# A change to a kernel

A Trainium2 kernel in Tile. Each change is traced through the code before it is run; then its result is given, and at the end why.

## The reference

~~~python
import jax, jax.numpy as jnp
from jax import lax
import numpy as np
D_MODEL = 1024
BATCH = 1
SEQ = 2048
DEPTH = 2
CHUNK = 64
PLE_DIM = 256
N_A = DEPTH // 2
N_B = DEPTH - N_A
POOL_WINDOWS = (2, 4, 8, 16)
N_POOL_GROUPS = len(POOL_WINDOWS)
POOL_GROUP_DIM = D_MODEL // N_POOL_GROUPS
POOL_WMAX = max(POOL_WINDOWS)
SB_HEADS = 16
SB_HEAD_DIM = D_MODEL // SB_HEADS
SB_SCALE = SB_HEAD_DIM ** -0.5
Q_BLOCK = 128
EPS = 1e-6
kernel_name = "yoco_pool_stickbreaking_hybrid"
def rms_norm(x, g):
    xf = x.astype(jnp.float32)
    y = xf * lax.rsqrt(jnp.mean(xf * xf, axis=-1, keepdims=True) + EPS)
    return (y * g.astype(jnp.float32)).astype(x.dtype)
def pool_mixer(h, w_in, w_group, scale, w_out):
    B, S, _ = h.shape
    u, z = jnp.split(h @ w_in, 2, axis=-1)
    u = u.reshape(B, S, N_POOL_GROUPS, POOL_GROUP_DIM)
    uf = u.astype(jnp.float32)
    cs = jnp.cumsum(uf, axis=1)
    cs_ext = jnp.pad(cs, ((0, 0), (POOL_WMAX, 0), (0, 0), (0, 0)))
    pos1 = jnp.arange(1, S + 1)
    means = []
    for g, w in enumerate(POOL_WINDOWS):
        lo = cs_ext[:, POOL_WMAX - w: POOL_WMAX - w + S, g]
        cnt = jnp.minimum(pos1, w).astype(jnp.float32)[None, :, None]
        means.append((cs[:, :, g] - lo) / cnt)
    pooled = (jnp.stack(means, axis=2) - uf).astype(h.dtype)
    mixed = jnp.einsum('bsgc,gcd->bsgd', pooled, w_group).reshape(B, S, D_MODEL) * scale
    return (mixed * jax.nn.silu(z)) @ w_out
def split_heads(t):
    B, S, _ = t.shape
    return t.reshape(B, S, SB_HEADS, SB_HEAD_DIM).transpose(0, 2, 1, 3)
def stick_breaking_attention(q, k, v):
    S = q.shape[2]
    outs = []
    for blk in range(S // Q_BLOCK):
        t0 = blk * Q_BLOCK
        L = t0 + Q_BLOCK
        logits = jnp.einsum('bhtd,bhsd->bhts', q[:, :, t0:L], k[:, :, :L]).astype(jnp.float32) * SB_SCALE
        t_idx = t0 + jnp.arange(Q_BLOCK)[:, None]
        s_idx = jnp.arange(L)[None, :]
        mask = s_idx < t_idx
        log_keep = jnp.where(mask, jax.nn.log_sigmoid(-logits), 0.0)
        later = lax.cumsum(log_keep, axis=log_keep.ndim - 1, reverse=True) - log_keep
        log_a = jax.nn.log_sigmoid(logits) + later
        a = jnp.where(mask, jnp.exp(log_a), 0.0)
        outs.append(jnp.einsum('bhts,bhsd->bhtd', a.astype(v.dtype), v[:, :, :L]))
    return jnp.concatenate(outs, axis=2)
def setup_inputs(seed: int = 0) -> dict:
    key = jax.random.key(seed)
    ks = jax.random.split(key, 20)
    D, C = D_MODEL, POOL_GROUP_DIM
    f32 = jnp.float32
    def nrm(k, shape, fan_in, gain=1.0):
        return jax.random.normal(k, shape, f32) * (gain * fan_in ** -0.5)
    def gain(k, shape):
        return 1.0 + 0.05 * jax.random.normal(k, shape, f32)
    return {
        "x": jax.random.normal(ks[0], (BATCH, SEQ, D), f32),
        "p": jax.random.normal(ks[1], (DEPTH, BATCH, SEQ, PLE_DIM), f32),
        "a_norm": gain(ks[2], (N_A, D)),
        "a_w_in": nrm(ks[3], (N_A, D, 2 * D), D),
        "a_w_group": nrm(ks[4], (N_A, N_POOL_GROUPS, C, C), C),
        "a_scale": gain(ks[5], (N_A, D)),
        "a_w_out": nrm(ks[6], (N_A, D, D), D, 0.5),
        "kv_norm": gain(ks[7], (D,)),
        "w_kv": nrm(ks[8], (D, 2 * D), D),
        "k_norm": gain(ks[9], (SB_HEAD_DIM,)),
        "b_norm": gain(ks[10], (N_B, D)),
        "b_w_in": nrm(ks[11], (N_B, D, 2 * D), D),
        "b_q_norm": gain(ks[12], (N_B, SB_HEAD_DIM)),
        "b_w_out": nrm(ks[13], (N_B, D, D), D, 0.5),
        "ple_w": nrm(ks[14], (DEPTH, PLE_DIM, D), PLE_DIM, 0.5),
        "ple_gate_w": nrm(ks[15], (DEPTH, D, D), D),
    }
def reference(x, p, a_norm, a_w_in, a_w_group, a_scale, a_w_out, kv_norm, w_kv, k_norm,
              b_norm, b_w_in, b_q_norm, b_w_out, ple_w, ple_gate_w):
    B, S, _ = x.shape
    k_sh = v_sh = None
    for i in range(DEPTH):
        if i < N_A:
            h = rms_norm(x, a_norm[i])
            x = x + pool_mixer(h, a_w_in[i], a_w_group[i], a_scale[i], a_w_out[i])
        else:
            j = i - N_A
            if j == 0:
                kv_in = rms_norm(x, kv_norm)
                k_all, v_all = jnp.split(kv_in @ w_kv, 2, axis=-1)
                k_sh = rms_norm(split_heads(k_all), k_norm)
                v_sh = split_heads(v_all)
            h = rms_norm(x, b_norm[j])
            q, z = jnp.split(h @ b_w_in[j], 2, axis=-1)
            q = rms_norm(split_heads(q), b_q_norm[j])
            o = stick_breaking_attention(q, k_sh, v_sh)
            o = o.transpose(0, 2, 1, 3).reshape(B, S, D_MODEL)
            x = x + (o * jax.nn.silu(z)) @ b_w_out[j]
        x = x + (p[i] @ ple_w[i]) * jax.nn.sigmoid(x @ ple_gate_w[i])
    return x
_drawn_inputs = setup_inputs
def setup_inputs(seed=0):
    import zlib
    import numpy as np
    out = dict(_drawn_inputs(seed))
    spreads = {}
    factors = {'a_norm': 3.169,
     'a_scale': 4.426,
     'kv_norm': 6.002,
     'k_norm': 8.0,
     'b_norm': 5.954,
     'b_q_norm': 8.0}
    for name, (base, spread) in spreads.items():
        noise = np.random.default_rng([zlib.crc32(name.encode()), seed]).standard_normal(out[name].shape)
        drawn = base * np.exp(spread * noise) if base else spread * noise
        out[name] = __import__('jax').numpy.asarray(drawn.astype(out[name].dtype))
    for name, factor in factors.items():
        out[name] = (out[name] * factor).astype(out[name].dtype)
    return out
~~~

## The kernel

This version passes the check below. Parts that the changes do not touch are left out, as marked.

~~~python
from contextlib import ExitStack
import concourse.bass as bass
import concourse.tile as tile
from concourse import mybir
from concourse._compat import with_exitstack
from concourse.masks import make_identity
F32 = mybir.dt.float32
F32R = mybir.dt.float32r
AF = mybir.ActivationFunctionType
ALU = mybir.AluOpType
AX = mybir.AxisListType
P = 128
D = 1024
S = 2048
KT = D // P
NH = 16
HD = 64
PLE = 256
W5 = 512
NSUB = S // W5
EPS = 1e-6
WIN = (2, 4, 8, 16)
HALO = 16
# ... lines 24 to 26 left out
def trunk_kernel(ctx, tc, x, p, a_norm, a_w_in, a_w_group, a_scale, a_w_out, kv_norm, w_kv,
                 k_norm, b_norm, b_w_in, b_q_norm, b_w_out, ple_w, ple_gate_w, out):
    nc = tc.nc
    V, A, G, T = nc.vector, nc.scalar, nc.gpsimd, nc.tensor
# ... lines 31 to 45 left out
    g_s, g_b, g_kv = (gains[:, i * KT : (i + 1) * KT] for i in range(3))
    gqk = cp.tile([P, 1], F32, name="gqk")
    qscale = cp.tile([P, NSUB * 4, NH], F32, name="qscale")
    r2all = cp.tile([P, NSUB, 4], F32, name="r2all")
    r2s = [r2all[:, s, :] for s in range(NSUB)]
    x2d = [[dram.tile([P, W5], F32, name=f"x2d{s}_{o}") for o in range(KT)] for s in range(NSUB)]
    x2p = [[dram.tile([P, 2, W5], F32, name=f"x2p{s}_{o}") for o in range(KT)] for s in range(NSUB)]
    zd = [[dram.tile([P, W5], F32, name=f"zd{s}_{o}") for o in range(KT)] for s in range(NSUB)]
    qd = [[dram.tile([P, 2, W5], F32, name=f"qd{s}_{m}") for m in range(NH // 2)] for s in range(NSUB)]
    kd = [[dram.tile([P, 2, W5], F32, name=f"kd{s}_{m}") for m in range(NH // 2)] for s in range(NSUB)]
    vd = [[dram.tile([8, P, 4, P], F32, name=f"vd{s}_{b}") for b in range(2)] for s in range(NSUB)]
    ve = [[dram.tile([4, W5], F32, name=f"ve{s}_{b}") for b in range(2)] for s in range(NSUB)]
# ... lines 58 to 61 left out
    wtd = {(kind, t, k): dram.tile([P, W5], F32, name=f"wt_{kind}{t}_{k}")
           for kind in "qkv" for t in (1, 2, 3, 4) for k in range(4)}
    def rsqrt_mean(out_ap, ss, n, pool, tag):
        w = ss.shape[-1]
        ms = pool.tile([P, w], F32, tag=tag + "ms", name="ms")
        G.tensor_scalar(out=ms, in0=ss, scalar1=1.0 / n, scalar2=EPS, op0=ALU.mult, op1=ALU.add)
# ... lines 68 to 70 left out
    def load_w(pools, src, kts, c0, n, gain=None, kept=None, stay=lambda ins: ins):
# ... lines 72 to 75 left out
        for k0 in range(0, kts, kk):
# ... lines 77 to 84 left out
            if gain is None:
# ... lines 86 to 88 left out
            else:
                for j in range(kk):
                    g = gain[:, k0 + j : k0 + j + 1]
                    A.activation(out=pr[:, 0, j], in_=raw[:, j], func=AF.Identity, scale=g)
                    V.scalar_tensor_tensor(out=pr[:, 1, j], in0=raw[:, j], scalar=g, in1=f(pr[:, 0, j]),
                                           op0=ALU.mult, op1=ALU.subtract)
            if kept is not None:
                d = split_once[kept, c0, k0] = dram.tile([P, 2, kk, n], F32, name=f"{kept}_{c0}_{k0}")
                nc.sync.dma_start(out=d, in_=f(pr))
        return units
    def load_block(pools, src, base, gain, kind, block):
        wpairs = pools
        units = []
        for k in range(4):
# ... lines 103 to 106 left out
            if block in (1, 2, 3, 4):
                nc.sync.dma_start(out=raw, in_=wtd[kind, block, k])
# ... lines 109 to 112 left out
            else:
                row, half = {"11": (0, 0), "21": (4, 0), "22": (4, 1)}[block]
                col = base + (half ^ (kind == "v")) * W5
                nc.sync.dma_start(out=raw, in_=src[(row + k) * P : (row + k + 1) * P, col : col + W5])
                g = gain[:, row + k : row + k + 1]
                A.activation(out=pr[:, 0, 0], in_=raw, func=AF.Identity, scale=g)
                V.scalar_tensor_tensor(out=pr[:, 1, 0], in0=raw, scalar=g, in1=f(pr[:, 0, 0]),
                                       op0=ALU.mult, op1=ALU.subtract)
# ... lines 121 to 124 left out
    def product(pss_, units, acts, c0s, order=None, beside=(), begin=True, end=True):
# ... lines 126 to 134 left out
        for _ in beside:
            pass
    io = ctx.enter_context(tc.tile_pool(name="io", bufs=10))
# ... lines 138 to 140 left out
    def pair(nm):
        return act.tile([P, 2, W5], F32R, tag="act", name=nm)
    def load_q(c, h):
        qa = io.tile([P, W5], F32R, tag="io", name="qa")
        qb = io.tile([P, W5], F32R, tag="io", name="qb")
        rows = qd[c][h // 2][h % 2 * HD : (h % 2 + 1) * HD]
        for l in range(2):
            nc.sync.dma_start(out=f(qa)[l * HD : (l + 1) * HD], in_=rows[:, l])
            nc.sync.dma_start(out=f(qb)[(1 - l) * HD : (2 - l) * HD], in_=rows[:, l])
        return qa, qb
    def load_k(kc, h):
        kk = io.tile([P, W5], F32R, tag="io", name="kk")
        rows = kd[kc][h // 2][h % 2 * HD : (h % 2 + 1) * HD]
        for l in range(2):
            nc.sync.dma_start(out=f(kk)[l * HD : (l + 1) * HD], in_=rows[:, l])
        return kk
# ... lines 157 to 164 left out
            nc.sync.dma_start(out=f(pr), in_=u)
            units.append(pr)
        return units
    early = {"v": [], "s": []}
    with ExitStack() as st:
        wpair = st.enter_context(tc.tile_pool(name="wpair", bufs=6))
        wp = (wpair, wboth)
        t2 = st.enter_context(tc.tile_pool(name="t2", bufs=2))
        psd = st.enter_context(tc.tile_pool(name="psd", bufs=4, space=bass.MemoryType.PSUM))
        pst = st.enter_context(tc.tile_pool(name="pst", bufs=2, space=bass.MemoryType.PSUM))
        def dense():
            state["d"] += 1
            return (psd if state["d"] % 3 else psboth).tile([P, W5], F32, tag="psd", name="psd")
# ... lines 178 to 184 stand in the diff
            V.memset(halo[o][0], 0.0)
        def bcast(r, nm, rb=None):
            ps = turned()
            for j in range(4):
                ins = T.transpose(ps[:, j, :], r[:, j : j + 1].to_broadcast([P, P]), ident)
                if j == 0:
                    tc.keep_in_program_order(ins)
            if rb is None:
                rb = t2.tile([P, W5], F32, tag="rb", name="rb" + nm, bufs=1)
            A.copy(out=rb, in_=ps.rearrange("q j t -> q (j t)"))
            return rb
        def split(pr, src, lo):
            A.copy(out=pr[:, 0], in_=src)
            lo.tensor_tensor(out=pr[:, 1], in0=src, in1=f(pr[:, 0]), op=ALU.subtract)
        late = []
        def settle():
            while late:
                late.pop(0)()
        chunk = [{"zs": {}, "m": {}, "fold": {}} for _ in range(NSUB)]
        def load_x(s, q):
            xs = chunk[s].setdefault("xs", [])
            xs.append([])
            for jp in range(2):
# ... lines 208 to 211 left out
                if s:
                    tc.keep_in_program_order(ins)
                xs[q].append(xin)
        def prep(s):
            stay = (lambda ins: ins) if s else tc.keep_in_program_order
            xs, col = chunk[s]["xs"], chunk[s].setdefault("x", [])
            parts = t2.tile([P, 4, 4], F32, tag="parts", name="parts")
            def squares(q):
                for j in range(4):
                    stay(A.activation(out=tmp("junk")[:, 0 : 2 * P], in_=xs[q][j // 2][:, j % 2, :], func=AF.Square,
                                      accum_out=parts[:, q, j : j + 1]))
            def norm():
                r = t2.tile([P, 4], F32, tag="rx", name="rx")
                s2 = t2.tile([P, 2, 4], F32, tag="s2x", name="s2x")
                ss = t2.tile([P, 4], F32, tag="ssx", name="ssx")
                V.tensor_tensor(out=s2, in0=parts[:, 0:2], in1=parts[:, 2:4], op=ALU.add)
                V.tensor_tensor(out=ss, in0=s2[:, 0], in1=s2[:, 1], op=ALU.add)
                rsqrt_mean(r, ss, D, t2, "x")
                chunk[s]["r"] = r
# ... lines 231 to 252 left out
        def load_first(g):
            srcr = a_w_in[0].rearrange("(k q) n -> q k n", q=P)
            wz0["c0"] = D + g * 256
            for q in range(4):
                load_x(0, q)
                raw = (t2.tile([P, 2, 256], F32, tag="t4", name="wraw", bufs=3) if q < 3
# ... lines 259 to 261 left out
        def first_weights(q):
# ... lines 263 to 265 left out
            for j in range(2):
                ga = g_a[:, 2 * q + j : 2 * q + j + 1]
                tc.keep_in_program_order(
                    A.activation(out=pr[:, 0, j], in_=raw[:, j], func=AF.Identity, scale=ga))
                V.scalar_tensor_tensor(out=pr[:, 1, j], in0=raw[:, j], scalar=ga, in1=f(pr[:, 0, j]),
                                       op0=ALU.mult, op1=ALU.subtract)
# ... lines 272 to 275 left out
            late.append(store)
        def first_beside():
            raws, wg = chunk[0]["fold"].pop(3)
# ... lines 279 to 281 left out
            def behind():
                for kt in range(KT):
                    next(lead, None)
                    if kt == 4:
                        wg.extend(load_w(wp, a_w_group[0, 3], 2, 0, 256, stay=tc.keep_in_program_order))
# ... lines 287 to 305 left out
        def fold(g, raws, wg):
            units = chunk[0].setdefault("wu", {})[g] = []
# ... lines 308 to 316 left out
            def mapped(i):
# ... lines 318 to 328 left out
                for e in range(2):
                    ga = g_a[:, 2 * i + e : 2 * i + e + 1]
                    A.activation(out=pr[:, 0, e], in_=ps[:, e * 256 : (e + 1) * 256], func=AF.Identity, scale=ga)
                    V.scalar_tensor_tensor(out=pr[:, 1, e], in0=ps[:, e * 256 : (e + 1) * 256], scalar=ga,
                                           in1=f(pr[:, 0, e]), op0=ALU.mult, op1=ALU.subtract)
                units.append(pr)
                d = split_once["wi", g * 256, 2 * i] = dram.tile([P, 2, 2, 256], F32, name=f"wu_{g}_{i}")
# ... lines 336 to 342 left out
        def run_z(s, g, wz):
            ck = chunk[s]
# ... lines 345 to 349 left out
            else:
                beside = fold(g, *ck["fold"].pop(g))
# ... lines 352 to 357 left out
            for k in range(2):
                zr, sg = tmp("zr"), tmp("sg")
                V.tensor_tensor(out=zr, in0=pss2[k], in1=ck["rb"], op=ALU.mult)
                A.activation(out=sg, in_=zr, func=AF.Sigmoid)
                G.tensor_tensor(out=zr, in0=zr, in1=sg, op=ALU.mult)
                zs.append(zr)
            ck["zs"][g] = zs
        def run_u(s, g, wu):
            ck, win = chunk[s], WIN[g]
            pss2 = [dense(), dense()]
            product(pss2, wu or ck["wu"].pop(g), ck["x"], (0, P))
            for k in range(2):
                o = 2 * g + k
                ub = t2.tile([P, HALO + W5], F32, tag="ub", name="ub", bufs=2)
                G.tensor_copy(out=ub[:, 0:HALO], in_=halo[o][s % 2])
                V.tensor_tensor(out=ub[:, HALO:], in0=pss2[k], in1=ck["rb"], op=ALU.mult)
                G.tensor_copy(out=halo[o][(s + 1) % 2], in_=ub[:, W5 : W5 + HALO])
                cur, lo, sh = ub, 0, 1
                while sh < win:
                    nx = t2.tile([P, HALO + W5], F32, tag="us", name="us", bufs=2)
# ... lines 378 to 381 left out
                po = tmp("po")
                V.scalar_tensor_tensor(out=po, in0=cur[:, HALO:], scalar=1.0 / win, in1=ub[:, HALO:],
                                       op0=ALU.mult, op1=ALU.subtract)
                if s == 0:
                    t0 = t2.tile([P, HALO], F32, tag="t0", name="t0")
                    V.tensor_tensor(out=t0, in0=cur[:, HALO : 2 * HALO], in1=rcnt[:, g], op=ALU.mult)
                    V.tensor_tensor(out=po[:, 0:HALO], in0=t0, in1=ub[:, HALO : 2 * HALO], op=ALU.subtract)
                V.scalar_tensor_tensor(out=po, in0=po, scalar=g_s[:, o : o + 1], in1=ck["zs"][g][k],
                                       op0=ALU.mult, op1=ALU.mult)
                pr = ck["m"][o] = pair("mp")
                if g:
                    late.append(lambda pr=pr, po=po: split(pr, po, G))
                else:
                    split(pr, po, V)
        def whole(prs, nm, place=None):
            ts = []
            for pr in prs:
                ts.append((place or tmp)(nm))
                G.tensor_tensor(out=ts[-1], in0=f(pr[:, 0]), in1=f(pr[:, 1]), op=ALU.add)
            return ts
        def run_o(s, b, wo):
            ck = chunk[s]
            ts = whole(ck["x"][2 * b : 2 * b + 2], "ta")
            pss2 = [dense(), dense()]
            if b < 2:
# ... lines 407 to 410 left out
                for (pss2, wo, ts), b in ((ck.pop("o"), 0), ((pss2, wo, ts), 1)):
# ... lines 412 to 416 left out
        def residual(s, ts, pss2):
            ck = chunk[s]
# ... lines 419 to 424 left out
        def fetch_p(s):
            chunk[s]["pin"] = pin = [io.tile([P, 2, PLE], F32, tag="io", name="pin") for _ in range(2)]
# ... lines 427 to 429 left out
        def load_p(s):
            pin, col = chunk[s].pop("pin"), []
# ... lines 432 to 438 left out
            chunk[s]["p"] = col
        def run_g(s, b, wg, wl):
            ck = chunk[s]
# ... lines 442 to 445 left out
            def turning():
                for kt in range(KT):
                    if kt in (3, 6) and s % 2 == 0:
                        next(chunk[s]["nxt"], None)
# ... lines 450 to 452 left out
            sgs = [tmp("sg2"), tmp("sg2")]
            for k in range(2):
                A.activation(out=sgs[k], in_=pss2[k], func=AF.Sigmoid)
            for k in range(2):
                V.tensor_tensor(out=sgs[k], in0=pls[k], in1=sgs[k], op=ALU.mult)
# ... lines 458 to 464 left out
            for k in range(2):
                o, t = 2 * b + k, ts[k]
                sq = tmp("sq")
                A.activation(out=sq, in_=t, func=AF.Square)
                if o:
                    na = t2.tile([P, W5], F32, tag="acc", name="acc")
                    G.tensor_tensor(out=na, in0=ck["acc"], in1=sq, op=ALU.add)
                    sq = na
                ck["acc"] = sq
        def norm2(s):
            ck = chunk[s]
            if "r2" not in ck:
                ps = turned()
                for j in range(4):
                    T.matmul(ps[:, 0, j : j + 1], ck["acc"][:, j * P : (j + 1) * P], ones, start=True, stop=True)
                ss = t2.tile([P, 4], F32, tag="ssx", name="ss2")
                A.copy(out=ss, in_=ps[:, 0, 0:4])
                rsqrt_mean(r2s[s], ss, D, t2, "x")
                ck["r2"] = r2s[s]
        def rj(s, j):
            return chunk[s]["r2"][:, j : j + 1]
        def out_tile(kind, s, b, j):
            if kind == "v" and s == NSUB - 1 and b:
# ... lines 488 to 494 stand in the diff
            todo.append((clock[0] + k, fn))
        def tick():
            clock[0] += 1
            for item in [t for t in todo if t[0] <= clock[0]]:
                todo.remove(item)
                item[1]()
            if lag and lag[0][0] <= clock[0]:
                lag.pop(0)[1]()
        def load_left(e, name, ks):
            cp_ = couple[e // 2]
            for k in ks:
                pr = pair(name)
                src = x2p[e + 1][4 + k] if name == "a22" else x2p[e][k + (4 if name == "a12" else 0)]
# ... lines 508 to 532 left out
        def run_block(e, kind, block, ws):
            cp_ = couple[e // 2]
            left = cp_[{"11": "a11", "21": "a12", 2: "s2", 1: "s1", "22": "s4", 3: "s3", 4: "a22"}[block]]
            begin = block in ("11", 2, 1, 3)
            banks, sums, nexts = (cp_[n].setdefault(kind, {}) for n in ("banks", "sums", "next"))
            for i in range(4):
# ... lines 539 to 546 left out
                if block in ("11", 1):
                    if i % 2 == 0:
                        cp_["pair", kind, block] = f(pair("sum"))
                    (sums if block == "11" else nexts)[i] = cp_["pair", kind, block][:, i % 2]
                first, second = int(kind == "v"), int(kind != "v")
                if block == "11":
                    A.copy(out=sums[i], in_=ps)
                elif block == 2:
                    V.tensor_tensor(out=sums[i], in0=ps, in1=sums[i], op=ALU.add)
                elif block == 1:
                    V.tensor_tensor(out=nexts[i], in0=ps, in1=sums[i], op=ALU.add)
                elif block == "21":
                    final(kind, e, first, i, ps, None)
                elif block == "22":
                    final(kind, e, second, i, ps, sums[i])
                elif block == 3:
                    final(kind, e + 1, second, i, ps, nexts[i])
                else:
                    final(kind, e + 1, first, i, ps, sums[i])
                if kind != "q" and block in (3, 4) and i % 2 and "nxt" in chunk[e + 1]:
                    next(chunk[e + 1]["nxt"], None)
                tick()
        def final(kind, s, b, j, ps, more):
            t = out_tile(kind, s, b, j)
            r2 = r2s[s][:, j : j + 1]
            if kind == "v":
                if more is None:
                    A.activation(out=t, in_=ps, func=AF.Identity, scale=r2)
                else:
                    V.tensor_tensor(out=t, in0=ps, in1=more, op=ALU.add)
                    A.activation(out=t, in_=t, func=AF.Identity, scale=r2)
                later(1, lambda: values(s, b, j, t))
                return
            if more is None:
                A.copy(out=t, in_=ps)
            else:
                V.tensor_tensor(out=t, in0=ps, in1=more, op=ALU.add)
            keyed(s, kind, b, j, t, r2)
        def values(s, b, j, vr):
            last = s == NSUB - 1 and b
            queue = nc.sync if last else nc.scalar
            vrs, parts = chunk[s].setdefault(("vr", b), {}), chunk[s].setdefault(("vs", b), {})
            vr8 = vr.rearrange("q (h d) -> q h d", d=HD)
# ... lines 590 to 597 stand in the diff
                for lo, hi in ((0, 112), (112, P - 1)):
                    stay(queue.dma_start(out=vs[lo + 1 : hi + 1], in_=vr[lo:hi]))
            def first(j, stay=lambda ins: ins):
                vs = parts[j]
                if j:
                    stay(queue.dma_start(out=vs[0:1], in_=vrs[j - 1][P - 1 : P]))
                elif s:
                    stay(queue.dma_start(out=vs[0:1], in_=ve[s - 1][b][3:4]))
                else:
                    V.memset(vs[0:1], 0.0)
            if last:
                early["s"].append((j, lambda: (rows(tc.keep_in_program_order), first(j, tc.keep_in_program_order))))
                early["v"].append((j, lambda: differences(s, b, j, vr8, vs.rearrange("q (h d) -> q h d", d=HD))))
                return
            rows()
            for i in (j, j + 1):
                if i in parts and (not i or i - 1 in vrs):
                    first(i)
                    both = [a[i].rearrange("q (h d) -> q h d", d=HD) for a in (vrs, parts)]
                    late.append(lambda i=i, both=both: differences(s, b, i, *both))
            while len(late) > 2:
                late.pop(0)()
        def differences(s, b, j, vr, vs):
            if s == NSUB - 1 and b:
                stay = tc.keep_in_program_order
                vv = pair("vv").rearrange("q e (g n) -> q (e g) n", n=2 * HD).rearrange("q h (e d) -> q h e d", d=HD)
            else:
                stay = lambda ins: ins
                vv = t2.tile([P, 8, 2, HD], F32R, tag="t4", name="vv", bufs=3)
            stay(G.tensor_tensor(out=vs, in0=vs, in1=vr, op=ALU.subtract))
            stay(A.copy(out=vv[:, :, 0, :], in_=vs))
            stay(V.tensor_tensor(out=vv[:, :, 1, :], in0=vs, in1=f(vv[:, :, 0, :]), op=ALU.subtract))
            stay(nc.sync.dma_start(
# ... lines 631 to 641 stand in the diff
                                op0=ALU.mult, op1=ALU.mult)
# ... lines 643 to 656 stand in the diff
            if j % 2 == 0:
                return
            def finish(m):
                pt = turned()
                for i in range(4):
                    ins = T.transpose(
                        pt[:, i, :],
                        rows[j - 1 + i % 2][:, 2 * (m + i // 2) : 2 * (m + i // 2) + 2, :].rearrange("q h d -> q (h d)"),
                        ident)
                    if i == 0:
                        tc.keep_in_program_order(ins)
                pt = pt.rearrange("q j t -> q (j t)")
                hl = t2.tile([P, 2, W5], F32R, tag="t4", name="hl", bufs=3)
                if kind == "k":
                    split(hl, pt, V)
                else:
                    A.activation(out=hl[:, 0], in_=pt, func=AF.Identity, scale=gqk)
                    V.scalar_tensor_tensor(out=hl[:, 1], in0=pt, scalar=gqk, in1=f(hl[:, 0]),
                                           op0=ALU.mult, op1=ALU.subtract)
                dst = kd if kind == "k" else qd
                for e in range(2):
                    nc.sync.dma_start(out=dst[s][4 * b + m + e][:, :, (j - 1) * P : (j + 1) * P],
                                      in_=f(hl)[:, :, e * 2 * P : (e + 1) * 2 * P])
            for m in (0, 2):
                lag.append((clock[0] + 2, lambda m=m: finish(m)))
        def turn_rows(dst, rows):
            n = rows.shape[0]
            pt = turned()
            T.transpose(pt[:, 0, :n], rows, ident[:n, :n])
            return A.copy(out=dst, in_=pt[:, 0, :n])
        def load_gains(vs, dst):
            rows = t2.tile([len(vs) * KT, P], F32, tag="grow", name="grow", bufs=1)
            for i, v in enumerate(vs):
                (nc.scalar if state["first"] else nc.sync).dma_start(
                    out=rows[i * KT : (i + 1) * KT], in_=v.rearrange("(k q) -> k q", q=P))
            return turn_rows(dst, rows)
        def load_head_gains():
            rows = t2.tile([2, P], F32, tag="hrow", name="hrow", bufs=1)
            for i, v in enumerate((k_norm, b_q_norm[0])):
                for e in range(2):
                    nc.sync.dma_start(out=rows[i : i + 1, e * HD : (e + 1) * HD], in_=v.rearrange("(o d) -> o d", o=1))
            gs = t2.tile([P, 2], F32, tag="gs", name="gs", bufs=1)
            turn_rows(gs, rows)
            V.scalar_tensor_tensor(out=gqk, in0=gs[:, 1:2], scalar=HD ** -0.5, in1=gs[:, 0:1],
                                   op0=ALU.mult, op1=ALU.mult)
        steps = []
        for s in range(NSUB):
            for g in (3, 2, 1, 0):
                def load(g=g, s=s, z=0):
                    if not s and z and g < 3:
                        chunk[0]["fold"][g] = load_fold(g)
                    if not s and not z:
                        return (None,)
                    return (load_w(wp, a_w_in[0], KT, z * D + g * 256, 256, g_a, "wi"),)
                steps.append((lambda load=load: load(z=1), lambda *w, s=s, g=g: run_z(s, g, *w)))
                steps.append((load, lambda *w, s=s, g=g: run_u(s, g, *w)))
            for b in range(4):
                steps.append((lambda b=b: (load_w(wp, a_w_out[0], KT, b * 256, 256),),
                              lambda *w, s=s, b=b: run_o(s, b, *w)))
            for b in range(4):
                steps.append((lambda b=b: (load_w(wp, ple_gate_w[0], KT, b * 256, 256),
                                           load_w(wp, ple_w[0], 2, b * 256, 256)),
                              lambda *w, s=s, b=b: run_g(s, b, *w)))
            if s % 2 == 0:
                continue
            for blocks in (("11", "21"), (2,), (1, "22"), (3, 4)):
                for kind, wsrc, base, gain in (("q", b_w_in[0], 0, g_b), ("k", w_kv, 0, g_kv), ("v", w_kv, D, g_kv)):
                    for block in blocks:
                        def load(wsrc=wsrc, base=base, gain=gain, kind=kind, block=block):
                            return (load_block(wp, wsrc, base, gain, kind, block),)
                        steps.append((load, lambda *w, e=s - 1, kind=kind, block=block: run_block(e, kind, block, *w)))
        def combine(kind, src, base, gain, k):
            half = []
            for row in (k, 4 + k):
                raw = f(t2.tile([P, 2, W5], F32R, tag="t4", name="craw", bufs=3))
                nc.sync.dma_start(out=raw.rearrange("q e n -> q (e n)"), in_=src[row * P : (row + 1) * P, base : base + D])
                g = gain[:, row : row + 1]
                A.activation(out=raw, in_=raw, func=AF.Identity, scale=g)
                half.append(raw)
            (b11, b12), (b21, b22) = ((h[:, kind == "v"], h[:, kind != "v"]) for h in half)
            t3, t2_ = tmp("ct3"), tmp("ct2")
            G.tensor_tensor(out=t3, in0=b22, in1=b12, op=ALU.subtract)
            G.tensor_tensor(out=b12, in0=b12, in1=b11, op=ALU.subtract)
# ... lines 740 to 743 left out
        def keep(src, kts, k0, o, dst, gain=None):
            raw = io.tile([P, kts, P], F32, tag="io", name="kraw")
            nc.sync.dma_start(out=raw, in_=src.rearrange("(k q) n -> q k n", q=P)[:, k0 : k0 + kts, o * P : (o + 1) * P])
            pr = t2.tile([P, 2, kts, P], F32R, tag="t4", name="kpair", bufs=3)
            if gain is None:
                split(pr, raw, G)
            else:
                for j in range(kts):
                    g = gain[:, k0 + j : k0 + j + 1]
                    A.activation(out=pr[:, 0, j], in_=raw[:, j], func=AF.Identity, scale=g)
                    V.scalar_tensor_tensor(out=pr[:, 1, j], in0=raw[:, j], scalar=g, in1=f(pr[:, 0, j]),
                                           op0=ALU.mult, op1=ALU.subtract)
            nc.sync.dma_start(out=dst, in_=f(pr))
        kept = []
        for o in range(KT):
            for i in range(2):
                kept.append(lambda o=o, i=i: keep(b_w_in[0], 4, 4 * i, 8 + o, wzd[o][:, i], g_b))
                kept.append(lambda o=o, i=i: keep(b_w_out[0], 4, 4 * i, o, wod[o][:, i]))
                kept.append(lambda o=o, i=i: keep(ple_gate_w[1], 4, 4 * i, o, wgd[o][:, i]))
            kept.append(lambda o=o: keep(ple_w[1], 2, 0, o, wld[o]))
        combos = [lambda kind=kind, src=src, base=base, gain=gain, k=k: combine(kind, src, base, gain, k)
                  for kind, src, base, gain in (("q", b_w_in[0], 0, g_b), ("k", w_kv, 0, g_kv), ("v", w_kv, D, g_kv))
# ... lines 766 to 772 stand in the diff
            aside.setdefault(place, []).append(fn)
        assert len(places) == len(kept)
        turned_gain = load_gains([a_norm[0]], g_a)
        load_first(3)
        chunk[0]["fold"][3] = load_fold(3)
        tc.keep_in_program_order(turned_gain)
        state["first"] = False
        ready = [(None,)]
        place = [(s, n) for s in range(NSUB) for n in range(37 if s % 2 else 16)]
        for i, (_, run) in enumerate(steps):
            s, step = place[i]
            n = step - 16
            if step == 10:
# ... lines 786 to 798 left out
            if s % 2 and step in (13, 14):
                load_left(s - 1, "a11", (2 * step - 26, 2 * step - 25))
            if s % 2 and step in (15, 16):
                load_left(s - 1, "a12", (2 * step - 30, 2 * step - 29))
            if s == NSUB - 1 and n in (18, 19, 20):
                for o in (2 * n - 36, 2 * n - 35):
                    pr = pair("xz")
                    nc.sync.dma_start(out=f(pr), in_=x2p[s][o])
                    chunk[s].setdefault("xz", []).append(pr)
            if s % 2:
                quarter = n - 15
            else:
                quarter = step - 11
            if s + 1 < NSUB and 0 <= quarter < 4:
                load_x(s + 1, quarter)
                if "nxt" not in chunk[s]:
                    chunk[s]["nxt"] = prep(s + 1)
            ahead_of = 3 if step >= 14 and s % 2 else 2
            while len(ready) < ahead_of and i + len(ready) < len(steps):
# ... lines 818 to 830 stand in the diff
        assert not aside
        while todo or lag:
            tick()
        early["v"] = [fn for _, fn in sorted(early["v"], key=lambda a: a[0])]
        early["s"] = [fn for _, fn in sorted(early["s"], key=lambda a: a[0])]
        settle()
    with ExitStack() as st:
        kap = st.enter_context(tc.tile_pool(name="kap", bufs=1))
        ppool = st.enter_context(tc.tile_pool(name="ppool", bufs=12))
        t2 = st.enter_context(tc.tile_pool(name="s2", bufs=2))
        psa = st.enter_context(tc.tile_pool(name="psa", bufs=2, space=bass.MemoryType.PSUM))
        pso = st.enter_context(tc.tile_pool(name="pso", bufs=2, space=bass.MemoryType.PSUM))
        psl = st.enter_context(tc.tile_pool(name="psl", bufs=2, space=bass.MemoryType.PSUM))
# ... lines 844 to 849 left out
        G.affine_select(out=ahead[:, W5 - P :], in_=ahead[:, W5 - P :], pattern=[[-1, P]], compare_op=ALU.is_gt,
                        fill=1.0, base=0, channel_multiplier=1)
# ... lines 852 to 864 left out
        def settle(n=None):
            while due and (n is None or min(due, key=lambda d: d[0])[0] <= n):
# ... lines 867 to 869 left out
        def stay(ins):
            return ins if tail[0] else tc.keep_in_program_order(ins)
        def load_ends(c):
            raw = t2.tile([8, W5], F32, tag="tmp", name="ends", bufs=4)
            for b in range(2):
                nc.sync.dma_start(out=raw[4 * b : 4 * b + 4], in_=ve[c][b])
            def turned():
# ... lines 877 to 879 left out
                en = t2.tile([P, NH // 2, 4], F32, tag="en", name="en")
# ... lines 881 to 883 left out
        def front(st, j):
# ... lines 885 to 887 left out
            qs = slice(j * P, (j + 1) * P)
            (qa, qb), kk = st["q"], st["k"]
            T.matmul(ps[:, :w], qa[:, qs], kk[:, :w], start=True, stop=False)
            T.matmul(ps[:, :w], qb[:, qs], kk[:, :w], start=False, stop=True)
# ... lines 892 to 894 left out
            def scan():
                pp = ppool.tile([P, W5], F32, tag="pp", name="pp")
                if st["diag"]:
                    V.tensor_tensor_scan(out=pp[:, r0:][:, ::-1], data0=kp[:, r0:][:, ::-1],
                                         data1=ahead[:, r0:][:, ::-1], initial=1.0, op0=ALU.mult, op1=ALU.max)
                else:
                    V.tensor_tensor_scan(out=pp[:, ::-1], data0=kp[:, ::-1], data1=zeros.to_broadcast([P, W5]),
                                         initial=st["carry"][j], op0=ALU.mult, op1=ALU.add)
# ... lines 903 to 916 left out
        def gather(st, kt):
# ... lines 918 to 920 left out
            po, at, vv = st["o"][0], st["at"].pop(kt), st["v"]
            T.matmul(po[:, cs], vv[:, kt, :], at[:, 0, cs], start=(st["diag"] and kt == 0), stop=False)
            T.matmul(po[:, cs], vv[:, kt, :], at[:, 1, cs], start=False, stop=(st["last"] and kt == 3))
            if st["last"] and kt == 3:
                half, os, c, h2 = st["h"] % 2, st["os"], st["c"], st["h"] // 2
                mine, other = slice(half * HD, (half + 1) * HD), slice((1 - half) * HD, (2 - half) * HD)
                def gated():
                    zt = t2.tile([P, W5], F32, tag="zt", name="zt", bufs=1)
# ... lines 929 to 933 left out
                    G.tensor_tensor(out=os, in0=os, in1=zt, op=ALU.mult)
# ... lines 935 to 962 left out
        def gate_z(c):
            xs = chunk[c].get("xz", [])
# ... lines 965 to 968 left out
            ps = (psl if "w" in early else psa).tile([P, 4, P], F32, tag="psl" if "w" in early else "psa", name="psar")
            for j in range(4):
                T.transpose(ps[:, j, :], r2s[c][:, j : j + 1].to_broadcast([P, P]), ident)
            rb = kap.tile([P, W5], F32, tag="rb", name="rb")
            A.copy(out=rb, in_=ps.rearrange("q j t -> q (j t)"))
            for o in range(KT):
                wz = early.pop("w") if "w" in early else stored(wzd[o])
                ps = dense()
                yield from piecewise(ps, wz, xs, 0)
                zr = t2.tile([P, W5], F32, tag="tmp", name="zr", bufs=4)
                V.tensor_tensor(out=zr, in0=ps, in1=rb, op=ALU.mult)
                def silu(o=o, zr=zr):
                    sg = t2.tile([P, W5], F32, tag="tmp", name="sgz", bufs=4)
                    stay(A.activation(out=sg, in_=zr, func=AF.Sigmoid))
                    G.tensor_tensor(out=zr, in0=zr, in1=sg, op=ALU.mult)
                    nc.sync.dma_start(out=zd[c][o], in_=zr)
                soon(1, silu)
                if c == 0:
                    pair_up(NSUB - 1)
        POSTZ = 8 * 24
        POST = 8 * 24 + 8 * 31 + 2
        def post(c):
            pin = t2.tile([P, 4, PLE], F32, tag="pin", name="pin", bufs=1)
            nc.sync.dma_start(out=pin, in_=p[1, 0, c * W5 : (c + 1) * W5, :].rearrange("(j q) n -> q j n", q=P))
            x3, og = [], ogs[c]
            while len(og) < 8:
                pair_up(c)
            settle()
            for o in range(KT):
                wo = stored(wod[o])
                xr = t2.tile([P, W5], F32, tag="tmp", name="xr", bufs=4)
# ... lines 1000 to 1020 left out
            late = []
            for o in range(KT):
# ... lines 1023 to 1026 left out
                sg = t2.tile([P, W5], F32, tag="tmp", name="sg", bufs=4)
# ... lines 1028 to 1031 left out
                V.tensor_tensor(out=sg, in0=pl, in1=sg, op=ALU.mult)
                (V if tail[0] else G).tensor_tensor(out=sg, in0=sg, in1=f(x3[o][:, 1]), op=ALU.add)
                summed = soon(2, lambda o=o, sg=sg: V.tensor_tensor(out=sg, in0=sg, in1=f(x3[o][:, 0]), op=ALU.add))
                def finish(o=o, sg=sg, summed=summed):
# ... lines 1036 to 1039 left out
                    ot = t2.tile([P, 4, P], F32, tag="ot", name="ot", bufs=1)
# ... lines 1041 to 1044 left out
                if late:
                    late.pop()()
                late.append(finish)
# ... lines 1048 to 1050 left out
            late.pop()()
            yield
        def beside(c):
            if c < NSUB - 1:
# ... lines 1055 to 1058 left out
        outs = {c: [] for c in range(NSUB)}
        ogs = {c: [] for c in range(NSUB)}
        slots = []
        for c in range(NSUB - 1, -1, -1):
# ... lines 1063 to 1065 left out
        active, filler, owed, head = {}, beside(NSUB - 1), 0.0, {}
# ... lines 1067 to 1071 left out
        def begin(i):
            c, h, kc = slots[i]
            if kc == c:
                if h == 1:
                    early["ends"] = load_ends(c)
                os = head["os"] if h % 2 else t2.tile([P, W5], F32, tag="os", name="os", bufs=9)
                head.clear()
                head.update(q=early.pop("q", None) or load_q(c, h), carry=[None] * 4, o=[], os=os)
            kk = early["k"].pop(0) if early["k"] else load_k(kc, h)
            active[i] = dict(head, c=c, h=h, k=kk, v=load_v(kc, h), diag=kc == c, last=kc == 0, a=[], at={})
        for n in range(4 * len(slots) + LAG_G):
# ... lines 1083 to 1088 left out
            if i < len(slots):
# ... lines 1090 to 1096 left out
                if "ends" in early and j == 2:
                    early.pop("ends")()
# ... lines 1099 to 1101 left out
            while owed >= 1.0:
                next(filler, None)
                owed -= 1.0
            if n >= 4 and n % 4 == 1 and early["s"]:
                early["s"].pop(0)()
            if n >= LAG_G and n % 4 == 2 and early["v"]:
                early["v"].pop(0)()
            settle(n)
            i3, j3 = divmod(n - LAG_G, 4)
            if 0 <= i3 < len(slots):
                gather(active[i3], j3)
                if j3 == 3:
                    active.pop(i3)
            for c in range(NSUB - 1, 0, -1):
                if len(outs[c]) == 8 and c not in done:
                    done.add(c)
                    for _ in filler:
# ... lines 1119 to 1123 left out
        for _ in filler:
            settle()
        tail[0] = 1
        for _ in post(0):
            pass
_INS = ['x', 'p', 'a_norm', 'a_w_in', 'a_w_group', 'a_scale', 'a_w_out', 'kv_norm', 'w_kv', 'k_norm',
        'b_norm', 'b_w_in', 'b_q_norm', 'b_w_out', 'ple_w', 'ple_gate_w']
# ... lines 1131 to 1151 left out
~~~

## The check

Each version is built for the chip and then run in the instruction-level simulator with its race detector on. The run must end, and the outputs must be finite and agree with the reference within bounds. A version can fail by a data race, a semaphore race, a deadlock, NaN or inf, wrong values, a read of memory that it has not written, or a refusal by the build. The simulator fills memory that was never written with NaN and refuses most reads of bytes that still belong to an earlier tile. Tile gives a tile its slot at its first write; tiles of one tag take their slots in the order in which the code first writes them, while other ready work may be reordered; a deadlock over slots is found when the kernel is built.

## Change 1, to the kernel above

~~~diff
--- before.py
+++ after.py
@@ -178,7 +178,7 @@
         def turned():
             return pst.tile([P, 4, P], F32, tag="pst", name="pst")
         def tmp(nm):
-            return t2.tile([P, W5], F32, tag="tmp", name=nm, bufs=8)
+            return t2.tile([P, W5], F32, tag="tmp", name=nm, bufs=10)
         hp = st.enter_context(tc.tile_pool(name="hp", bufs=1))
         halo = [[hp.tile([P, HALO], F32, name=f"halo{o}_{i}") for i in range(2)] for o in range(KT)]
         for o in range(KT):
@@ -488,7 +488,12 @@
                 both = f(pair("vl"))
                 chunk[s].setdefault("vl", {})[j] = both[:, 1]
                 return both[:, 0]
-            return t2.tile([P, W5], F32, tag="tmp", name="vr" if kind == "v" else "qs", bufs=8)
+            return cell("vr" if kind == "v" else "qs")
+        def cell(nm):
+            nth[0] += 1
+            tag = ("tmp", "tmp", "ub", "tmp", "tmp", "us", "tmp")[nth[0] % 7]
+            return t2.tile([P, W5], F32, tag=tag, name=nm, bufs=10 if tag == "tmp" else 2)
+        nth = [0]
         couple = [{"banks": {}, "sums": {}, "next": {}} for _ in range(NSUB // 2)]
         clock, todo, lag = [0], [], []
         def later(k, fn):
@@ -590,8 +595,7 @@
             if last:
                 vs = chunk[s]["vl"][j]
             else:
-                nth[0] += 1
-                vs = t2.tile([P, W5], F32, tag=("qn", "ub", "us")[nth[0] % 3], name="vs", bufs=2)
+                vs = cell("vs")
             vrs[j], parts[j] = vr, vs
             queue.dma_start(out=ve[s][b][j : j + 1], in_=vr[P - 1 : P])
             def rows(stay=lambda ins: ins):
@@ -631,11 +635,11 @@
                 out=vd[s][b][:, :, j, :].rearrange("h q n -> q h n"), in_=f(vv).rearrange("q h e d -> q h (e d)")))
         def keyed(s, kind, b, j, qs, scale):
             qs = qs.rearrange("q (h d) -> q h d", d=HD)
-            sq = t2.tile([P, 8, HD], F32, tag="tmp", name="sqq", bufs=8)
+            sq = cell("sqq").rearrange("q (h d) -> q h d", d=HD)
             A.activation(out=sq, in_=qs, func=AF.Square, scale=scale)
-            ss = t2.tile([P, 8], F32, tag="ssq", name="ssq", bufs=4)
+            ss = t2.tile([P, 8], F32, tag="ssq", name="ssq", bufs=8)
             V.tensor_reduce(out=ss, in_=sq, op=ALU.add, axis=AX.X)
-            rq = t2.tile([P, 8], F32, tag="rq", name="rq", bufs=6)
+            rq = t2.tile([P, 8], F32, tag="rq", name="rq", bufs=10)
             rsqrt_mean(rq, ss, HD, t2, "q")
             if kind == "q":
                 G.tensor_scalar(out=qscale[:, 4 * s + j, 8 * b : 8 * b + 8], in0=rq, scalar1=scale, scalar2=-1.0,
@@ -643,14 +647,11 @@
                 turn_heads(s, kind, b, j, qs)
                 return
             G.tensor_scalar(out=rq, in0=rq, scalar1=scale, scalar2=None, op0=ALU.mult)
-            later(4, lambda: normed(s, kind, b, j, qs, rq))
-        nth = [0]
-        def normed(s, kind, b, j, qs, rq):
-            nth[0] += 1
-            qn = t2.tile([P, 8, HD], F32, tag=("qn", "ub", "us")[nth[0] % 3], name="qn", bufs=2)
-            wide = rq.unsqueeze(2).to_broadcast([P, 8, HD])
-            tc.keep_in_program_order(V.tensor_tensor(out=qn, in0=qs, in1=wide, op=ALU.mult))
-            turn_heads(s, kind, b, j, qn)
+            def normed():
+                wide = rq.unsqueeze(2).to_broadcast([P, 8, HD])
+                tc.keep_in_program_order(V.tensor_tensor(out=qs, in0=qs, in1=wide, op=ALU.mult))
+                turn_heads(s, kind, b, j, qs)
+            later(6, normed)
         def turn_heads(s, kind, b, j, rows_j):
             rows = chunk[s].setdefault((kind, b), {})
             rows[j] = rows_j
@@ -766,7 +767,7 @@
                   for k in range(4)]
         aside = {}
         for i, combo in enumerate(combos):
-            aside[i // 4 and 1, 8 + (i % 4 if i < 4 else i - 4)] = [combo]
+            aside[i // 6, (8, 9, 10, 12, 13, 14)[i % 6]] = [combo]
         places = [(1, 16 + i) for i in range(1, 21)] + [(s, i) for s in (2, 3) for i in (8, 9, 9, 10, 10, 11, 11, 12, 13, 14)]
         places += [(3, 16 + i) for i in range(1, 17)]
         for place, fn in zip(places, kept):
@@ -818,13 +819,13 @@
                 ready.append(steps[i + len(ready)][0]())
             if i + 1 == len(steps):
                 early["q"] = load_q(NSUB - 1, 0)
-                lag.append((clock[0], lambda: early.update(k=[load_k(NSUB - 1, 0), load_k(NSUB - 2, 0)])))
+                lag.append((clock[0] + 2, lambda: early.update(k=[load_k(NSUB - 1, 0), load_k(NSUB - 2, 0)])))
                 early["w"] = stored(wzd[0])
             run(*ready.pop(0))
             if not i:
                 load_gains([a_scale[0], b_norm[0], kv_norm], gains)
                 load_head_gains()
-            if n == 1 or s % 2 and not step:
+            if n == 8 or s % 2 and not step:
                 norm2(s - (not step))
             for fn in aside.pop((s, step), []):
                 fn()
~~~

### Trace

1. Hunks in diff order.
 - `tmp` goes from 8 to 10 bufs in pool t2 (one [P,512] F32 slot is 2 KiB per partition).
 - `out_tile` draws from a new `cell`, rotating the tags tmp (10), ub (2) and us (2) by `nth[0] % 7`.
 - `values` takes `vs` from `cell` instead of the qn/ub/us rotation.
 - `keyed` takes `sq` from `cell`; ssq goes 4 to 8 bufs, rq 6 to 10; tag `qn` goes.
 - `normed` multiplies in place into `qs` and is deferred by `later(6)` instead of `later(4)`.
 - The combos move to (0 or 1; steps 8, 9, 10, 12, 13, 14).
 - The early `load_k` lag entry becomes `clock[0] + 2`; `norm2(s)` moves from n == 1 to n == 8.

2. Space. tmp adds 2 × 2 KiB and qn gives back 2 × 2 KiB; ssq and rq add 8 slots of 32 bytes of data each. The printed growth is a few hundred bytes at most. The full total cannot be formed.

3. Names and shapes. `nth = [0]` now stands right after `cell`, before any block runs, so all callers of `cell` find it. `cell("sqq").rearrange("q (h d) -> q h d", d=HD)` gives [P,8,64], as before. The in-place multiply reads qs, reads rq broadcast and writes qs; the Square that also reads qs was traced earlier, so the tracked write-after-read orders it. Operands are SBUF F32 on VectorE, which is legal.

4. Slots: can `cell` run out? In a (3,4) group, k makes 8 qs tiles at ticks 1 to 8. `later` is called before the same iteration's `tick()`, so K_n is normalized at tick n+5. K1 and K2 are last read at tick 10, K3 and K4 at 12, K5 and K6 at 14, K7 and K8 at 16. The v tiles from `cell` begin at tick 9, each held until `len(late) > 2` or a later `settle()` pops it.
 For couple 0 the group starts with nth = 48. K1 takes nth 65 (mod 2, ub), K6 takes 75 (us), K8 takes 79 (ub). V1's vs takes 82 (us) and V3's vs takes 86 (ub, tick 11, after K1 is done). ub holds K8 and V3 then, two of two; us holds K6 and V1. At tick 12 tmp holds K3, K4, K5, K7, V2's two, V3's t and V4's two: nine of ten.
 Couple 1 (nth 144 at the start) has K2 and then V1 on ub, K7 and V2 on us, and about nine on tmp. The printed counts fit. Whether `late` is settled between smaller block groups lies in omitted lines.

5. rq: each lives six ticks, one per tick, inside 10 slots; ssq is consumed at once by the mean.

6. Combos. Indices 0..5 go to s = 0, 6..11 to s = 1. Both chunks have a step 14, so `assert not aside` is met. They write `wtd`, whose first reader is block 2, step 22, loaded about step 20. The last combo is traced at step 14. Closed by the step order.

7. norm2. The block steps are 16-21 for ("11","21"), 22-24 for (2,), 25-30 for (1,"22") and 31-36 for (3,4). n == 8 is step 24, while `final(kind, e + 1, ...)`, reading `r2s[s]`, starts at 31. `acc` is next rewritten in a later chunk's `run_g`. This closes too.

8. Early k load. Question: is `kd[3][0]` fully written when `load_k(NSUB - 1, 0)` is traced? Its writer is `finish(0)` for k with b = 0. In block 4, `final(kind, e + 1, first, ...)` has first = 0 for k, so these are K5..K8. Pair (K5,K6) writes columns 0:256, pair (K7,K8) columns 256:512, by `dst[s][4 * b + m + e][:, :, (j - 1) * P : (j + 1) * P]`.
 Number the ticks from k block 3: k uses 1-8, v block 3 uses 9-12, v block 4 (the last step) uses 13-16.

9. Old timing. With `later(4)`, K8 was normed at tick 11 and its two finishes were queued then, before the last step appended the load at clock 12. `lag` is popped from the front, so finishes ran at 13 and 14 and the load at 15: complete data.

10. New timing. K6 is normed at tick 11 and queues two entries due at 13. At clock 12, before `run`, the load is appended, due 14. K8 is due in `todo` at 7 + 6 = 13; in tick 13 its `turn_heads` appends two entries due 15, behind the load. `lag` is then [13, 13, load 14, 15, 15].
 Backlog check: K2's entries (due 9) pop at 9 and 10, K4's (due 11) at 11 and 12, so nothing else delays the queue. Tick 13 pops K5/K6 m = 0, tick 14 m = 2, tick 15 the load, tick 16 K7/K8 m = 0.
 The `+ 2` changes only the due time; `lag.pop(0)` never looks past position, so the load stays ahead.

11. Effect. `load_k` copies `rows[:, l]` for all 512 columns of `kd[3][0]`. At trace position 15 columns 256:512 of that DRAM tile have no writer; the only writer is traced later, so dependency tracking can only put the write after the read. `load_k(NSUB - 2, 0)` reads chunk 2, complete by then. `load_q(NSUB - 1, 0)` needs q tiles, whose finishes, queued without `later`, ended by tick 2. The omitted lines of `run_block` might alter tick counts, but the printed loop shows one `tick()` per i.

12. Weighing. Slot pressure is tight but fits in the printed counts. The early load is fixed by trace order and met on every schedule: half of the first k tile is fetched from DRAM never written, holding NaN, which would next enter the head 0 logits. The forecast is a read of unwritten memory, with NaN in the attention as its consequence.

Verdict before the run: it reads memory that it has not written, or goes out of bounds (chance of passing: 6 in 100).

### Result

The version produced NaN or inf.

~~~text
NonfiniteError: kd3_0_257 has 16384 nan elements, 50%
~~~

## Trying a fix

Step 10 found it: the early load stays ahead of the K7/K8 finishes. The message's kd3_0 is `kd[3][0]`; one copy reads 64 × 512 = 32768 elements, and the unwritten columns 256:512 are its 16384 NaN, 50%. The load must be queued after those finishes.

~~~diff
--- before.py
+++ after.py
@@ -820,5 +820,5 @@
             if i + 1 == len(steps):
                 early["q"] = load_q(NSUB - 1, 0)
-                lag.append((clock[0] + 2, lambda: early.update(k=[load_k(NSUB - 1, 0), load_k(NSUB - 2, 0)])))
+                later(2, lambda: lag.append((clock[0], lambda: early.update(k=[load_k(NSUB - 1, 0), load_k(NSUB - 2, 0)]))))
                 early["w"] = stored(wzd[0])
             run(*ready.pop(0))
~~~

The load enters `lag` at tick 14, behind the two K7/K8 entries queued at tick 13. They run at ticks 15 and 16 and the load at 17, inside the `while todo or lag` drain, so `early["k"]` is set before attention. No tile is added; only the two `kk` first writes move later among the `io` slots. The build already passed the changed slot counts, but the NaN may have hidden a later numeric or race fault. Chance of passing: 88 in 100.

The patched version passed the check.

The run confirms the order: with the load appended at tick 14, behind the two K7/K8 entries, the NaN is gone and the check passes; the patched version was not run on a chip. The patch cures the fault and keeps every other line of the change. It gives up an earlier load of the first two k tiles, now traced at tick 17 and not 15. Another place to mend is `finish` itself, after its stores to `kd`. The tick numbers given for the patch rest on one `tick()` per i, with lines of `run_block` left out.

## Why change 1 failed

The rule comes from `tick`: `lag` is popped strictly from the front, so a load placed on `lag` must be queued behind every `finish` on it that writes its bytes. Before the change `later(4, ...)` queued the last two k finishes at tick 11, ahead of the load appended at clock 12.

A chip would be harmed too (not run): the load has no earlier write of those columns to wait for, so that half would most likely hold old HBM bytes and spoil head 0's keys.

The trace in hindsight. The forecast was right. Step 10 decided it, by placing the load between the due-13 and due-15 entries; step 8 supplied the column ranges and step 11 the missing half. The result agrees with one `tick()` per i, without proving it. Step 4 was off by one tick for couple 1: the load takes tick 15, so K7 and K8 are last read at tick 17 and not 16. The slot margin in step 4 and the space total rested on left-out lines, but a deadlock over slots is found when the kernel is built, and this build finished, so neither stopped the version. The patched version passed with the same slot counts, the moved combos and `norm2` at n == 8, though no run tested any of these alone.

To carry over. When a deferral such as `later(4)` becomes `later(6)`, recount which entries reach a front-popped queue before each load that reads their DRAM tile; raising the load's due time does not move it behind entries queued later.
